# A change to a kernel

A Trainium2 kernel in Tile for eight cores. Each change is traced through the code before it is run; then its result is given, and at the end why.

## The inputs

From the reference program:

~~~python
D_MODEL = 1024
BATCH = 1
SEQ = 256
DEPTH = 2
D_MIX = D_MODEL
N_ATTN_HEADS = 8
HEAD_DIM = 64
D_ATTN = N_ATTN_HEADS * HEAD_DIM
D_LRU = D_MIX - D_ATTN
N_LRU_BLOCKS = 8
LRU_BLOCK = D_LRU // N_LRU_BLOCKS
CONV_WIDTH = 4
LRU_C = 8.0
DILATED_PATTERNS = ((128, 1), (512, 4), (2048, 16))
N_BUCKETS = 32
MAX_DISTANCE = 2048
D_IN = 3 * D_ATTN + 2 * D_LRU
D_FF_DENSE = 2816
N_EXPERTS = 8
TOP_K = 2
D_FF_EXPERT = 3584
N_DENSE = (DEPTH + 1) // 2
N_MOE = DEPTH // 2
DEEPNORM_ALPHA = (2.0 * DEPTH) ** 0.25
DEEPNORM_BETA = (8.0 * DEPTH) ** -0.25
LN_EPS = 1e-5
RMS_EPS = 1e-6
NEG_INF = -1e30
kernel_name = 'hybrid_rglru_dilated_attn_moe'
f32 = jnp.float32
_drawn_inputs = setup_float32
def setup_float32(seed: int = 0) -> dict:
    key = jax.random.key(0)
    ks = jax.random.split(key, 24)
    nrm = lambda k, shape, scale: jax.random.normal(k, shape, f32) * scale
    a0 = jax.random.uniform(ks[9], (DEPTH, D_LRU), f32, minval=0.9, maxval=0.999)
    s0 = a0 ** (1.0 / LRU_C)
    return {
        'x': nrm(ks[0], (BATCH, SEQ, D_MODEL), 1.0),
        'w_in': nrm(ks[1], (DEPTH, D_MODEL, D_IN), D_MODEL ** -0.5),
        'conv_w': nrm(ks[2], (DEPTH, CONV_WIDTH, 1, D_LRU), CONV_WIDTH ** -0.5),
        'conv_b': nrm(ks[3], (DEPTH, D_LRU), 0.01),
        'w_a': nrm(ks[4], (DEPTH, N_LRU_BLOCKS, LRU_BLOCK, LRU_BLOCK), LRU_BLOCK ** -0.5),
        'b_a': nrm(ks[5], (DEPTH, D_LRU), 0.01),
        'w_x': nrm(ks[6], (DEPTH, N_LRU_BLOCKS, LRU_BLOCK, LRU_BLOCK), LRU_BLOCK ** -0.5),
        'b_x': nrm(ks[7], (DEPTH, D_LRU), 0.01),
        'lru_lambda': jnp.log(s0) - jnp.log1p(-s0),
        'rel_bias': nrm(ks[8], (N_BUCKETS, N_ATTN_HEADS), 0.5),
        'g_attn': 1.0 + nrm(ks[10], (DEPTH, D_ATTN), 0.02),
        'g_lru': 1.0 + nrm(ks[11], (DEPTH, D_LRU), 0.02),
        'w_out': nrm(ks[12], (DEPTH, D_MIX, D_MODEL), D_MIX ** -0.5 * DEEPNORM_BETA),
        'ln1_g': 1.0 + nrm(ks[13], (DEPTH, D_MODEL), 0.02),
        'ln1_b': nrm(ks[14], (DEPTH, D_MODEL), 0.01),
        'ln2_g': 1.0 + nrm(ks[15], (DEPTH, D_MODEL), 0.02),
        'ln2_b': nrm(ks[16], (DEPTH, D_MODEL), 0.01),
        'ffn_w_gate': nrm(ks[17], (N_DENSE, D_MODEL, D_FF_DENSE), D_MODEL ** -0.5),
        'ffn_w_up': nrm(ks[18], (N_DENSE, D_MODEL, D_FF_DENSE), D_MODEL ** -0.5),
        'ffn_w_down': nrm(ks[19], (N_DENSE, D_FF_DENSE, D_MODEL), D_FF_DENSE ** -0.5 * DEEPNORM_BETA),
        'router_w': nrm(ks[20], (N_MOE, D_MODEL, N_EXPERTS), D_MODEL ** -0.5),
        'moe_w_gate': nrm(ks[21], (N_MOE, N_EXPERTS, D_MODEL, D_FF_EXPERT), D_MODEL ** -0.5),
        'moe_w_up': nrm(ks[22], (N_MOE, N_EXPERTS, D_MODEL, D_FF_EXPERT), D_MODEL ** -0.5),
        'moe_w_down': nrm(ks[23], (N_MOE, N_EXPERTS, D_FF_EXPERT, D_MODEL), D_FF_EXPERT ** -0.5 * DEEPNORM_BETA),
    }
def setup_float32(seed=0):
    import zlib
    import numpy as np
    out = dict(_drawn_inputs(seed))
    spreads = {}
    factors = {'b_a': 22.949, 'b_x': 8.0, 'g_attn': 6.386, 'g_lru': 11.953}
    for name, (base, spread) in spreads.items():
        noise = np.random.default_rng([zlib.crc32(name.encode()), seed]).standard_normal(out[name].shape)
        drawn = base * np.exp(spread * noise) if base else spread * noise
        out[name] = __import__('jax').numpy.asarray(drawn.astype(out[name].dtype))
    for name, factor in factors.items():
        out[name] = (out[name] * factor).astype(out[name].dtype)
    return out
def setup_inputs():
    return {k: jnp.asarray(v).astype(jnp.bfloat16) for k, v in setup_float32(0).items()}
~~~

## The kernel

This version passes the check below. Parts that the changes do not touch are left out, as marked.

~~~python
import numpy as np
import ml_dtypes
import concourse.bass as bass
from concourse import mybir
BF = mybir.dt.bfloat16
F32 = mybir.dt.float32
AF = mybir.ActivationFunctionType
OP = mybir.AluOpType
AX = mybir.AxisListType
M8 = ("core_a", "core_b", "hbm")
G = [list(range(8))]
ALPHA = 4.0 ** 0.25
FS = 352
ES = 448
def input_shard_spec():
    return {
        "conv_w": (None, None, None, M8),
        "conv_b": (None, M8),
        "w_a": (None, M8, None, None),
        "b_a": (None, M8),
        "w_x": (None, M8, None, None),
        "b_x": (None, M8),
# ... lines 23 to 32 left out
def _bucket(d):
    max_exact = 16
    dd = np.maximum(d, 1).astype(np.float32)
    large = max_exact + (np.log(dd / max_exact) / np.log(2048 / max_exact) * 16).astype(np.int32)
    large = np.minimum(large, 31)
    return np.where(d < max_exact, d, large).astype(np.int32)
# ... lines 39 to 49 left out
    big = np.zeros((128, 1152), np.float32)
# ... lines 51 to 61 left out
    return dict(big=big.astype(bf), sel=_sel().astype(bf))
def _sel():
    s = np.zeros((16, 256))
    s[0::2, :128] = 1 / 512
    s[1::2, 128:] = 1 / 512
    return s
def kernel(tc, ins, outs):
    nc = tc.nc
    V, S, P, T, SY = nc.vector, nc.scalar, nc.gpsimd, nc.tensor, nc.sync
# ... lines 71 to 74 left out
    L = slice(64, 128)
    H = slice(0, 64)
    with tc.sbuf_pool(name="keep", bufs=1) as kp, \
            tc.tile_pool(name="slots", bufs=6) as sp, \
            tc.psum_pool(name="ps", bufs=1) as pp, \
            tc.tile_pool(name="dr", bufs=1, space=bass.MemoryType.DRAM) as dp:
        def bank(i, dt=F32):
            n = 512 if dt == F32 else 1024
            return pp.tile([128, n], dt, name=f"bk{i}", tag=f"b{i}")
        def tl(shape, dt, tag, bufs=1):
            return kp.tile(shape, dt, name=tag, tag=tag, bufs=bufs)
        def slot():
            return sp.tile([128, 11264], BF, name="slot", tag="slot")
        def big():
            return tl([128, 5120], BF, "big", 2)
        def coll(*pairs):
            with tc.collective(replica_groups=G, shared_outs=[o for o, _, _ in pairs], sems=len(pairs)) as cc:
                incs = [cc.remote_dma_broadcast_einops(o, i, remote_sem=m, **kw) for m, (o, i, kw) in zip(cc.sems, pairs)]
                for m, n, (o, _, _) in zip(cc.sems, incs, pairs):
                    cc.wait_inc(m, n, acquire=[o])
        def halves(fn):
            return fn(V, slice(0, 5)), fn(P, slice(5, 8))
# ... lines 97 to 99 left out
        cb_ = kp.tile([128, 1152], BF, name="cb_")
        S.dma_start(out=cb_[:], in_=dram(cd["big"]))
        ident, meanc, ones, tri = (cb_[:, i * 128:(i + 1) * 128] for i in range(4))
        ohc, ind = cb_[0:34, 512:896], cb_[:, 896:898]
        wz = kp.tile([128, 512], BF, name="wz")
        V.memset(wz[:], 0.0)
        def warmup(n, src=None, b=7):
            src = wz[:] if src is None else src
            t = bank(b)
            for _ in range(n):
                T.matmul(t[:, 0:src.free_size()], lhsT=wz[:, 0:128], rhs=src, start=True, stop=True)
# ... lines 111 to 121 left out
        def after(d_, dep):
            if dep is not None:
                tc.add_manual_dep(d_.ins, dep.ins.name, mybir.DependencyInfo(mybir.DependencyClass.Sync, mybir.DependencyReason.DATA))
        def load_wi(l, dep=None):
            s_ = ins["w_in"][l].rearrange("(k p) (b c) -> p k b c", p=128, c=512)
            for n in (3, 4, 0, 1, 2):
                after(SY.dma_start(out=wi[l][n], in_=s_[:, :, n, bass.ds(pid * 64, 64)]), dep)
        def load_wo(l, dep=None):
            s_ = ins["w_out"][l].rearrange("(h r c) d -> h c r d", h=2, r=8)
            for h in range(2):
                after(SY.dma_start(out=wo[l][64 * h:64 * h + 64], in_=s_[h]), dep)
        load_wi(0)
        rb = kp.tile([34, 1], BF, name="rb")
        V.memset(rb[:], 1.0)
        S.dma_start(out=rb[0:32], in_=ins["rel_bias"][:, :])
        prm = kp.tile([18, 128], BF, name="prm")
        V.memset(prm[:], 0.0)
        P.dma_start(out=prm[0:8, 0:64], in_=ins["conv_w"].rearrange("l k o c -> (l k o) c"))
        for j, k in enumerate(("conv_b", "b_a", "b_x", "lru_lambda")):
            P.dma_start(out=prm[8 + 2 * j:10 + 2 * j, 0:64], in_=ins[k][:, :])
        S.dma_start(out=prm[16:18, 0:64], in_=ins["g_attn"][:, bass.ds(pid * 64, 64)])
        S.dma_start(out=prm[16:18, 64:128], in_=ins["g_lru"][:, bass.ds(pid * 64, 64)])
        wax = []
        for l in range(2):
            w = kp.tile([64, 2, 64], BF, name=f"wax{l}")
# ... lines 147 to 149 left out
        prl = kp.tile([64, 128], BF, name="prl")
        for j, k in enumerate(("ln1_g", "ln1_b", "ln2_g", "ln2_b")):
            P.dma_start(out=prl[16 * j:16 * j + 16, :], in_=ins[k].rearrange("l (r c) -> (l r) c", c=128))
        sel = kp.tile([16, 256], BF, name="sel")
        P.dma_start(out=sel[:], in_=dram(cd["sel"]))
# ... lines 155 to 158 left out
        V.tensor_tensor(out=rr[:, 1], in0=b6[0:1, 0:384], in1=rr[:, 0], op=OP.subtract)
        rrd = dp.tile([2, 384], BF, name="rrd")
# ... lines 161 to 164 left out
        toep = kp.tile([128, 256], F32, name="toep")
        rw = kp.tile([128, 8, 8], BF, name="rw")
        P.dma_start(out=rw[:], in_=ins["router_w"][0].rearrange("(k p) e -> p k e", p=128))
# ... lines 168 to 170 left out
        pieces = []
        def add_piece(dst, src_):
            pieces.append((dst, src_))
        for wt, nm in ((fg, "ffn_w_gate"), (fu, "ffn_w_up")):
# ... lines 175 to 179 left out
        wsl = {}
        def expert_pieces(e, t, gu=True, down=True):
            gu_ = t[:, 0:7168].rearrange("p (k f) -> p k f", k=8)
            dn = t[:, 7168:11264].rearrange("p (k d) -> p k d", k=4)
            wsl[e] = (gu_, dn, t)
            if gu:
                for m, nm in ((0, "moe_w_gate"), (448, "moe_w_up")):
                    s_ = ins[nm][0, e].rearrange("(k p) f -> p k f", p=128)
                    for k in (0, 4):
                        add_piece(gu_[:, k:k + 4, m:m + 448], s_[:, k:k + 4])
            if down:
                s_ = ins["moe_w_down"][0, e]
                add_piece(dn[:, 0:2], s_[0:256].rearrange("(k p) d -> p k d", p=128))
                add_piece(dn[:, 2], s_[256:384])
                add_piece(dn[0:64, 3], s_[384:448])
        def issue(n, dep=None):
            for _ in range(min(n, len(pieces))):
                dst, s_ = pieces.pop(0)
                after(SY.dma_start(out=dst, in_=s_), dep)
        eps6 = kp.tile([128, 1], F32, name="eps6")
        V.memset(eps6[:], 1e-6)
        pr = kp.tile([128, 18], F32, name="pr")
        lnp = kp.tile([128, 64], F32, name="lnp")
        lru = kp.tile([128, 8, 2], F32, name="lru")
        warm = kp.tile([128, 2], F32, name="warm")
        gl2 = kp.tile([128, 2], F32, name="gl2")
# ... lines 206 to 236 left out
        def layernorm(l, which, z):
# ... lines 238 to 261 left out
            return xn, xb, zs[:].rearrange("p k a t -> p (k a t)"), xd
        def gather_x(xb):
            xa = tl([128, 8, 8, 32], BF, "xa", 2)
            coll((xa[:], xb[:], dict(repeat="R p k t -> S p k R t")))
            return xa
        def mixer(l, rhs, tok, xown, nstream):
            w = wi[l]
            ug, qk, vv = bank(0), bank(1), bank(2)
# ... lines 270 to 315 left out
            S.activation(th[:, 1], ri[H, 256:512], AF.Tanh, bias=lru[H, 2, l:l + 1], scale=0.5)
            P.tensor_tensor(out=av[H, 2], in0=av[H, 0], in1=av[H, 0], op=OP.mult)
            P.tensor_scalar(out=gl[L, 0], in0=gl[L, 0], scalar1=0.044715, scalar2=1.0, op0=OP.mult, op1=OP.add)
            V.tensor_tensor(out=gl[L, 0], in0=gl[L, 0], in1=gp, op=OP.mult)
            S.activation(gl[L, 1], gl[L, 0], AF.Tanh, scale=0.7978845608028654)
            S.activation(pe[:, 0:128], sm[:, 0:128], AF.Exp, bias=mx[:, 0:1], accum_out=ls[:, 0:1])
            last = S.activation(pe[:, 128:384], sm[:, 128:384], AF.Exp, bias=mx[:, 1:2], accum_out=ls[:, 1:2])
            S.activation(warm[L, 0:1], gl[L, 1, 0:1], AF.Sqrt, scale=0.0, bias=ls[L, 1:2])
            V.scalar_tensor_tensor(out=av[H, 2], in0=av[H, 2], scalar=1.0, in1=av[H, 1], op0=OP.add, op1=OP.mult)
            V.tensor_scalar(out=av[H, 2], in0=av[H, 2], scalar1=0.0, scalar2=-0.25, op0=OP.min, op1=OP.mult)
            V.scalar_tensor_tensor(out=av[H, 1], in0=th[:, 1], scalar=1.0, in1=ub[:], op0=OP.add, op1=OP.mult)
            S.activation(av[H, 2], av[H, 2], AF.Sqrt)
            rl = tl([128, 2], F32, "rl")
            V.reciprocal(rl[:], ls[:])
            V.tensor_copy(v[:], vv[:, 0:128].rearrange("p (a c) -> p a c", a=2))
            dg = tl([128, 2, 128], BF, "q")
            for a in range(2):
                V.tensor_scalar(out=dg[:, a], in0=ident, scalar1=rl[:, a:a + 1], scalar2=None, op0=OP.mult)
            pt = bank(5)
            for j in range(3):
                T.matmul(pt[:, j * 128:(j + 1) * 128], lhsT=pe[:, j * 128:(j + 1) * 128], rhs=dg[:, min(j, 1)], start=True, stop=True)
            pts = tl([128, 384], BF, "pts")
            V.scalar_tensor_tensor(out=gl[L, 2], in0=gl[L, 1], scalar=1.0, in1=gp, op0=OP.add, op1=OP.mult)
            S.copy(pts[:], pt[:, 0:384])
            ob = bank(6)
            T.matmul(ob[0:64, 0:256], lhsT=v[:, 0, :], rhs=pts[:, 0:256], start=True, stop=False, skip_group_check=True)
            T.matmul(ob[0:64, 128:256], lhsT=v[:, 1, :], rhs=pts[:, 256:384], start=False, stop=True, skip_group_check=True)
            y = tl([128, 256], BF, "y")
            sq = tl([128, 256], BF, "sq")
            V.tensor_tensor(out=av[H, 1], in0=av[H, 1], in1=av[H, 2], op=OP.mult)
            V.tensor_tensor_scan(av[L, 3], av[H, 0], av[H, 1], 0.0, OP.mult, OP.add)
            S.activation(y[H, :], ob[0:64, 0:256], AF.Copy, scale=pr[0:64, 16 + l:17 + l])
            S.activation(sq[H], ob[0:64, 0:256], AF.Square)
            yl = V.scalar_tensor_tensor(out=y[L, :], in0=gl[L, 2], scalar=gl2[L, l:l + 1], in1=av[L, 3], op0=OP.mult, op1=OP.mult)
            V.tensor_tensor(out=gl[L, 0], in0=gl[L, 2], in1=av[L, 3], op=OP.mult)
            S.activation(sq[L], gl[L, 0], AF.Square, scale=0.5)
            b = bank(7)
            T.matmul(b[0:2, 0:256], lhsT=ind, rhs=sq[:], start=True, stop=True)
            ssq = tl([2, 256], BF, "ssq")
            lo = S.copy(ssq[:], b[0:2, 0:256])
            issue(nstream[0], yl)
            ya = tl([128, 8, 256], BF, "ya")
            sa = tl([16, 32], BF, "sa")
            coll((ya[:], y[:], dict(repeat="R p f -> S p R f")),
                 (sa[:], ssq[:].rearrange("p (s t) -> p s t", s=8), dict(rearrange="R p S f -> S (R p) f")))
            warmup(10, sq[:])
            ab = bank(0)
            bb2 = bank(1)
            first = None
            for r_ in range(8):
                mm = T.matmul(ab[:, 0:256], lhsT=wo[l][0:64, r_, :], rhs=ya[0:64, r_, :], start=(r_ == 0), stop=(r_ == 7))
                first = first or mm
                T.matmul(bb2[:, 0:256], lhsT=wo[l][L, r_, :], rhs=ya[L, r_, :], start=(r_ == 0), stop=(r_ == 7))
            mt = tl([128, 8, 2, 32], BF, "mt")
            V.tensor_copy(mt[:, :, 0, :], ab[:, 0:256].rearrange("p (s t) -> p s t", s=8))
            lo = S.copy(mt[:, :, 1, :], bb2[:, 0:256].rearrange("p (s t) -> p s t", s=8))
            ma = tl([128, 8, 2, 32], BF, "ma")
            if l == 1:
                expert_pieces(5, sb_)
            issue(nstream[1], lo)
            coll((ma[:], mt[:], dict(rearrange="R p S h t -> S p R h t")))
            warmup(8, mt[:].rearrange("p s h t -> p (s h t)"), b=3)
            sb = bank(2)
            for h in range(2):
                T.matmul(sb[:, h * 32:(h + 1) * 32], lhsT=sel[:, h * 128:(h + 1) * 128], rhs=sa[:], start=True, stop=True)
            rs = tl([128, 2, 32], F32, "rs")
            S.activation(rs[:], sb[:, 0:64].rearrange("p (a t) -> p a t", a=2), AF.Sqrt, bias=eps6[:])
            V.reciprocal(rs[:], rs[:])
            xs = tl([128, 8, 32], F32, "xs")
            S.mul(xs[:], xown[:], ALPHA)
            z = tl([128, 8, 32], F32, "z")
            z2 = tl([128, 8, 32], F32, "uc")
            row = lambda h, k: rs[:, h:h + 1].to_broadcast([128, k.stop - k.start, 32])
            fz, _ = halves(lambda E, k: E.tensor_tensor(out=z[:, k], in0=ma[:, k, 0], in1=row(0, k), op=OP.mult))
            halves(lambda E, k: E.tensor_tensor(out=z2[:, k], in0=ma[:, k, 1], in1=row(1, k), op=OP.mult))
            halves(lambda E, k: E.tensor_tensor(out=z[:, k], in0=z[:, k], in1=xs[:, k], op=OP.add))
            halves(lambda E, k: E.tensor_tensor(out=z[:, k], in0=z[:, k], in1=z2[:, k], op=OP.add))
            return layernorm(l, 0, z)
        est = [slot() for _ in range(4)]
        for t in est + [sa_, sb_]:
# ... lines 396 to 398 left out
        est += [sa_, sb_]
        rhs0 = lambda k: xT0[:, k, :]
        tok0 = lambda k, a: xT0[:, k, a * 128:(a + 1) * 128]
        load_wo(0)
        issue(8, xc)
        xn, xb, zs, xd = mixer(0, rhs0, tok0, xo, (2, 4))
        load_wi(1, xd)
        load_wo(1, xd)
        issue(4, xd)
        xa = gather_x(xb)
        warmup(10, zs)
        h = tl([128, 3, 256], BF, "sm")
        FT = [(0, 128), (128, 128), (256, 96)]
        first = None
        fb = [bank(i) for i in range(3)]
        th = tl([128, 3, 256], F32, "gl")
        for m, wt in enumerate((fg, fu)):
            for i, (f0, fn) in enumerate(FT):
                for k in range(8):
                    mm = T.matmul(fb[i][0:fn, m * 256:(m + 1) * 256], lhsT=wt[:, k, f0:f0 + fn], rhs=xa[:, k], start=(k == 0), stop=(k == 7))
                    first = first or mm
                if m == 0:
                    S.activation(th[0:fn, i], fb[i][0:fn, 0:256], AF.Tanh, scale=0.5)
                    V.scalar_tensor_tensor(out=th[0:fn, i], in0=th[0:fn, i], scalar=1.0, in1=fb[i][0:fn, 0:256], op0=OP.add, op1=OP.mult)
                else:
                    V.tensor_tensor(out=h[0:fn, i], in0=th[0:fn, i], in1=fb[i][0:fn, 256:512], op=OP.mult)
        S.activation(warm[0:64, 0:1], th[0:64, 2, 0:1], AF.Sqrt, scale=0.0)
        yT = big()[:, 0:2048].rearrange("p (s d t) -> p s d t", s=8, d=8)
        yb = [bank(3 + d) for d in range(4)]
        for i, (f0, fn) in enumerate(FT):
            for d in range(8):
                T.matmul(yb[d // 2][:, (d % 2) * 256:(d % 2 + 1) * 256], lhsT=fd[0:fn, i, d * 128:(d + 1) * 128], rhs=h[0:fn, i],
                         start=(i == 0 and d % 2 == 0), stop=(i == 2), skip_group_check=True)
        for d in range(4):
            lo = (V.tensor_copy if d % 2 else S.copy)(yT[:, :, 2 * d:2 * d + 2, :].rearrange("p s d t -> p d s t"), yb[d][:, 0:512].rearrange("p (d s t) -> p d s t", d=2, s=8))
        yr = big()[:, 0:2048].rearrange("p (r f) -> p r f", r=8)
        expert_pieces(4, sa_)
        issue(5, lo)
        coll((yr, yT.rearrange("p s d t -> p s (d t)"), dict(rearrange="R p S f -> S p R f")))
        warmup(8, yT[:, 7].rearrange("p d t -> p (d t)"))
        xs = tl([128, 8, 32], F32, "xs")
        S.mul(xs[:], xn[:], ALPHA)
        b = bank(0)
        first = None
        for r_ in range(8):
            mm = T.matmul(b[:, 0:256], lhsT=ident, rhs=yr[:, r_, :], start=(r_ == 0), stop=(r_ == 7))
            first = first or mm
        z = tl([128, 8, 32], F32, "z")
        V.scalar_tensor_tensor(out=z[:].rearrange("p k t -> p (k t)"), in0=b[:, 0:256], scalar=0.5, in1=xs[:].rearrange("p k t -> p (k t)"), op0=OP.mult, op1=OP.add)
        xn, xb, zs, xd = layernorm(0, 1, z)
        S.activation(warm[0:64, 0:1], xb[0:64, 0, 0:1], AF.Exp, scale=0.0)
        issue(9, xd)
        xa = gather_x(xb)
        warmup(9, zs)
        rhs1 = lambda k, xa=xa: xa[:, k]
        tok1 = lambda k, a, xa=xa: xa[:, k, a * 4:(a + 1) * 4].rearrange("p r t -> p (r t)")
        xn, xb, zs, xd = mixer(1, rhs1, tok1, xn, (2, 5))
        otok = tl([32, 1024], BF, "otok")
        def to_tokens(dst, xb):
            bs = [bank(0, BF), bank(1, BF)]
            for k in range(8):
                T.transpose(bs[k // 4][0:32, (k % 4) * 128:(k % 4 + 1) * 128], xb[:, k, :], ident)
            V.tensor_copy(dst[:, 0:512], bs[0][0:32, 0:512])
            S.copy(dst[:, 512:1024], bs[1][0:32, 0:512])
        to_tokens(otok, xb)
        rwf = kp.tile([128, 8, 8], F32, name="rwf")
        P.tensor_copy(rwf[:], rw[:])
        lb = bank(5)
        for k in range(8):
            T.matmul(lb[0:32, 0:8], lhsT=xn[:, k, :], rhs=rwf[:, k, :], start=(k == 0), stop=(k == 7))
        lg = kp.tile([32, 8], F32, name="lg")
        V.tensor_copy(lg[:], lb[0:32, 0:8])
        t8 = kp.tile([32, 8], F32, name="t8")
        ex = kp.tile([32, 8], F32, name="ex")
        rt1 = kp.tile([32, 16], BF, name="rt1")
        den = kp.tile([32, 2], F32, name="den")
        zz = kp.tile([32, 8], F32, name="zz")
        V.memset(zz[:], 0.0)
        V.max(t8[:], lg[:])
        sl = kp.tile([32, 8], F32, name="sl")
        V.tensor_scalar(out=sl[:], in0=lg[:], scalar1=t8[:, 1:2], scalar2=None, op0=OP.is_ge)
        V.tensor_copy(rt1[:, 0:8], sl[:])
        cs = kp.tile([32, 8], F32, name="cs")
        V.tensor_tensor_scan(cs[:], sl[:], zz[:], 0.0, OP.add, OP.add)
        V.tensor_tensor(out=rt1[:, 8:16], in0=cs[:], in1=sl[:], op=OP.subtract)
        xg = tl([128, 2, 1024], BF, "xtok")
        rt = kp.tile([128, 2, 16], BF, name="rt")
        tok_pat = dict(repeat="R (a t) d -> S (R t) a d", sizes=dict(a=2))
        coll((xg[:], otok[:], tok_pat), (rt[:], rt1[:], tok_pat))
        MB = [bank(i) for i in range(4)]
        for _ in range(3):
            for t in MB:
                T.matmul(t[:], lhsT=wz[:, 0:128], rhs=zs, start=True, stop=True)
        V.tensor_scalar(out=den[:, 1:2], in0=t8[:, 0:1], scalar1=-1.0, scalar2=None, op0=OP.mult)
        S.activation(ex[:], lg[:], AF.Exp, bias=den[:, 1:2])
        V.tensor_tensor(out=ex[:], in0=ex[:], in1=sl[:], op=OP.mult)
        V.tensor_reduce(out=den[:, 0:1], in_=ex[:], axis=AX.X, op=OP.add)
        V.reciprocal(den[:, 0:1], den[:, 0:1])
        cm1 = kp.tile([32, 8], BF, name="cm1")
        lo = V.tensor_scalar(out=cm1[:], in0=ex[:], scalar1=den[:, 0:1], scalar2=None, op0=OP.mult)
        S.activation(warm[0:32, 0:1], ex[:, 0:1], AF.Silu, scale=0.0)
        rc = kp.tile([128, 2, 8], BF, name="rc")
        issue(40, lo)
        coll((rc[:], cm1[:], tok_pat))
        iota = tl([128, 512], F32, "th")
        P.iota(iota[:], pattern=[[1, 512]], base=1, channel_multiplier=0, allow_small_or_imprecise_dtypes=True)
        b2 = bank(7)
        for a in range(2):
            T.matmul(b2[0:1, 0:16], lhsT=ones[:, 0:1], rhs=rt[:, a, 0:16], start=(a == 0), stop=(a == 1))
        ci = kp.tile([1, 32], mybir.dt.int32, name="ci")
        V.tensor_copy(ci[:, 0:16], b2[0:1, 0:16])
        b = bank(6)
        pos = b[:, 0:16].rearrange("p (a e) -> p a e", a=2)
        T.matmul(pos, lhsT=tri, rhs=rt[:, :, 0:8], start=True, stop=False, skip_group_check=True)
        T.matmul(pos[:, 1], lhsT=ones, rhs=rt[:, 0, 0:8], start=False, stop=False, skip_group_check=True)
        for a in range(2):
            T.matmul(pos, lhsT=ones, rhs=rt[:, a, 8:16].unsqueeze(1).to_broadcast([128, 2, 8]), start=False, stop=(a == 1), skip_group_check=True)
        ps1 = kp.tile([128, 2, 8], F32, name="ps1")
        V.scalar_tensor_tensor(out=ps1[:], in0=pos, scalar=1.0, in1=rt[:, :, 0:8], op0=OP.add, op1=OP.mult)
        p8 = kp.tile([128, 2, 8], F32, name="p8")
        for a in range(2):
            V.max(p8[:, a], ps1[:, a])
        pmt = tl([128, 2, 2, 512], BF, "ya")
        pm, pt_ = pmt[:, 0], pmt[:, 1]
        xsel = big()[:].rearrange("p (k j) -> p k j", k=8)
        P.memset(xsel[:, :, 512:640], 0.0)
        def onehot(c0, c1, engines):
            for a in range(2):
                engines[a].tensor_scalar(out=pt_[:, a, c0:c1], in0=iota[:, c0:c1], scalar1=p8[:, a, 0:1], scalar2=None, op0=OP.is_equal)
                V.scalar_tensor_tensor(out=pm[:, a, c0:c1], in0=iota[:, c0:c1], scalar=p8[:, a, 1:2], in1=pt_[:, a, c0:c1], op0=OP.is_equal, op1=OP.add)
        def gather(c):
            for hh in range(2):
                b = MB[4 + 2 * (c % 2) + hh]
                for k in range(4):
                    for a in range(2):
                        T.matmul(b[:, k * 128:(k + 1) * 128], lhsT=xg[:, a, (hh * 4 + k) * 128:(hh * 4 + k + 1) * 128], rhs=pm[:, a, c * 128:(c + 1) * 128], start=(a == 0), stop=(a == 1))
                (V.tensor_copy if hh else S.copy)(xsel[:, hh * 4:hh * 4 + 4, c * 128:(c + 1) * 128], b[:, 0:512].rearrange("p (k j) -> p k j", k=4))
        for _ in range(4):
            T.matmul(MB[3][:], lhsT=wz[:, 0:128], rhs=xg[:, 0, 0:512], start=True, stop=True)
        onehot(0, 128, (V, V))
        MB += [bank(i) for i in range(4, 8)]
        gather(0)
        onehot(128, 512, (P, P))
        yT = big()[:].rearrange("p (k j) -> p k j", k=8)
        cf = kp.tile([1, 32], F32, name="cf")
        P.tensor_copy(cf[:, 0:16], ci[:, 0:16])
        P.tensor_scalar(out=cf[:, 16:24], in0=cf[:, 0:8], scalar1=-128.0, scalar2=None, op0=OP.add)
        P.tensor_tensor(out=cf[:, 16:24], in0=cf[:, 16:24], in1=cf[:, 8:16], op=OP.add)
        P.tensor_scalar(out=cf[:, 16:24], in0=cf[:, 16:24], scalar1=0.0, scalar2=None, op0=OP.max)
        V.tensor_reduce(out=cf[:, 24:25], in_=cf[:, 0:8], axis=AX.X, op=OP.max)
        ci2 = kp.tile([1, 32], mybir.dt.int32, name="ci2")
        P.tensor_copy(ci2[:, 0:25], cf[:, 0:25])
        ENG = [mybir.EngineType.PE, mybir.EngineType.Activation, mybir.EngineType.DVE]
        ENGD = ENG + [mybir.EngineType.SP, mybir.EngineType.Pool]
        def val(i, mx=512, engines=ENG):
            return nc.values_load(ci2[0:1, i:i + 1], engines=engines, min_val=0, max_val=mx)
        def start(e):
            if e in (0, 8):
                return 64 * e
            return nc.values_load(ci[0:1, 8 + e:9 + e], engines=ENG + [mybir.EngineType.Pool], min_val=0, max_val=512,
                                  skip_runtime_bounds_check_because="a start is a sum of 0/1 selections, two for each of 256 tokens")
        par = [0]
        hes = [kp.tile([128, 4, 128], BF, name=f"he{i}") for i in range(3)]
        for t in hes:
            P.memset(t[64:128, 3], 0.0)
        def cols(win, n):
            return slice(win, win + n) if isinstance(win, int) else bass.ds(win, n)
        def sized(n, body):
            if n is None:
                body(128)
                return
            with tc.If(n > 64) as c:
                body(128)
            with c.Else():
                body(64)
        def up(e, win, n=None):
            gu_, dn, _ = wsl[e]
            o = par[0] % 3
            par[0] += 1
            g, u = MB[2 * o], MB[2 * o + 1]
            if e == 0:
                xw = xsel[:, :, 0:128]
            else:
                xw = tl([128, 8, 128], BF, ("gl", "otok")[par[0] % 2])
                P.tensor_copy(xw[:], xsel[:, :, cols(win, 128)])
            def body(w):
                for i in range(7):
                    t, c = (g, i) if i < 4 else (u, i - 4)
                    for k in range(8):
                        T.matmul(t[:, c * 128:c * 128 + w], lhsT=gu_[:, k, i * 128:(i + 1) * 128], rhs=xw[:, k, 0:w], start=(k == 0), stop=(k == 7))
            sized(n, body)
            sg = tl([128, 4, 128], F32, "xa", 2)
            he = hes[o]
            g = g[:].rearrange("p (i n) -> p i n", i=4)
            u = u[:].rearrange("p (i n) -> p i n", i=4)
            S.activation(sg[:, 0:3], g[:, 0:3], AF.Silu)
            S.activation(sg[0:64, 3], g[0:64, 3], AF.Silu)
            V.tensor_tensor(out=he[0:64, 0], in0=sg[0:64, 0], in1=g[64:128, 3], op=OP.mult)
            V.tensor_tensor(out=he[64:128, 0:3], in0=sg[64:128, 0:3], in1=u[0:64, 0:3], op=OP.mult)
            V.tensor_tensor(out=he[0:64, 1:4], in0=sg[0:64, 1:4], in1=u[64:128, 0:3], op=OP.mult)
            return (he,)
        def down(e, win, he):
            gu_, dn, _ = wsl[e]
            bs = MB[6:8]
            for d in range(8):
                for i in range(4):
                    T.matmul(bs[d // 4][:, d % 4 * 128:(d % 4 + 1) * 128], lhsT=dn[:, i, d * 128:(d + 1) * 128], rhs=he[:, i, :], start=(i == 0), stop=(i == 3))
            for hh in range(2):
                S.copy(yT[:, hh * 4:hh * 4 + 4, cols(win, 128)], bs[hh][:].rearrange("p (k j) -> p k j", k=4))
        def overflow(flag):
            with tc.If(flag > 128, preferred_fallthrough_block=False):
                for e in (2, 3, 4, 5, 6, 7, 0, 1):
                    n = val(e, engines=ENGD)
                    with tc.If(n > 128, preferred_fallthrough_block=False):
                        if e < 2:
                            expert_pieces(e, wsl[2 + e][2])
                            issue(40)
                        win = val(16 + e, 384, ENG + [mybir.EngineType.Pool])
                        down(e, win, *up(e, win))
        prev = []
        for e in range(8):
            win, nxt = (start(0), start(1)) if e == 0 else (nxt, start(e + 1))
            n = nxt - win
            cur = (e, win) + up(e, win, n)
            if e == 0:
                for c in range(1, 4):
                    gather(c)
            prev.append(cur)
            if e >= 2:
                down(*prev.pop(0))
            if e < 2:
                expert_pieces(6 + e, est[e], down=False)
            if e in (2, 3):
                expert_pieces(4 + e, est[e - 2], gu=False)
            issue(40)
            if e == 2:
                eq = kp.tile([128, 4, 8], F32, name="eq")
                cw_ = kp.tile([128, 4], F32, name="cw_")
                wcm = tl([128, 2, 1024], BF, "av")
                wm = wcm[:, 0].rearrange("p (a j) -> p a j", a=2)
                cm = wcm[:, 1].rearrange("p (j t) -> p j t", j=4)
                for a in range(2):
                    for s in range(2):
                        i = a * 2 + s
                        V.scalar_tensor_tensor(out=eq[:, i], in0=ps1[:, a], scalar=p8[:, a, s:s + 1], in1=rc[:, a], op0=OP.is_equal, op1=OP.mult)
                        V.tensor_reduce(out=cw_[:, i:i + 1], in_=eq[:, i], axis=AX.X, op=OP.add)
                    V.tensor_scalar(out=pt_[:, a], in0=iota[:], scalar1=p8[:, a, 0:1], scalar2=cw_[:, 2 * a:2 * a + 1], op0=OP.is_equal, op1=OP.mult)
                    V.tensor_scalar(out=wm[:, a], in0=iota[:], scalar1=p8[:, a, 1:2], scalar2=cw_[:, 2 * a + 1:2 * a + 2], op0=OP.is_equal, op1=OP.mult)
                    P.tensor_tensor(out=wm[:, a], in0=wm[:, a], in1=pt_[:, a], op=OP.add)
                for a in range(2):
                    b = MB[6 + a]
                    for j in range(4):
                        T.matmul(b[:, j * 128:(j + 1) * 128], lhsT=wm[:, a, j * 128:(j + 1) * 128], rhs=ident, start=True, stop=True)
                    V.tensor_copy(cm[:, :, a * 128:(a + 1) * 128], b[:].rearrange("p (j t) -> p j t", j=4))
        for c in prev:
            down(*c)
        overflow(val(24, engines=ENGD))
        S.activation(warm[0:64, 0:1], yT[0:64, 0, 0:1], AF.Sqrt, scale=0.0)
        yr = big()[:, 0:4096].rearrange("p (r j) -> p r j", r=8)
        coll(*[(yr[:, :, c:c + 256], yT[:, :, c:c + 256], dict(rearrange="R p S f -> S p R f")) for c in (0, 256)])
        warmup(1, yT[:, 0, 0:512], b=1)
        b = bank(0)
        ys = tl([128, 4, 128], BF, "uc")
        for j in range(4):
            for r_ in range(8):
                T.matmul(b[:, j * 128:(j + 1) * 128], lhsT=yr[:, r_, j * 128:(j + 1) * 128], rhs=ident, start=(r_ == 0), stop=(r_ == 7))
        V.tensor_copy(ys[:], b[:, 0:512].rearrange("p (j d) -> p j d", j=4))
        b = bank(1)
        for j in range(4):
            T.matmul(b[:, 0:256], lhsT=ys[:, j], rhs=cm[:, j], start=(j == 0), stop=(j == 3))
        ft = kp.tile([128, 8, 2, 16], BF, name="ft")
        V.tensor_copy(ft[:].rearrange("p s a t -> p a s t"), b[:, 0:256].rearrange("p (a s t) -> p a s t", a=2, s=8))
        fa = kp.tile([128, 8, 32], BF, name="fa")
        coll((fa[:], ft[:].rearrange("p s a t -> p s (a t)"), dict(rearrange="R p S f -> S p R f")))
        z = tl([128, 8, 32], F32, "z")
        V.scalar_tensor_tensor(out=z[:], in0=xn[:], scalar=ALPHA, in1=fa[:], op0=OP.mult, op1=OP.add)
        xn, xb, zs, xd = layernorm(1, 1, z)
        ot = tl([32, 1024], BF, "otok")
        to_tokens(ot, xb)
        oa = sa_[0:32, 0:8192].rearrange("p (r d) -> p r d", r=8)
        coll((oa, ot[:], dict(repeat="R p f -> S p R f")))
        SY.dma_start(out=out[0].rearrange("(r p) d -> p r d", r=8), in_=oa)
~~~

## The check

Each version is built for the chip and then run in the instruction-level simulator with its race detector on. The run must end, and the outputs must be finite and agree with the reference within bounds. A version can fail by a data race, a semaphore race, a deadlock, NaN or inf, wrong values, a read of memory that it has not written, or a refusal by the build. The simulator fills memory that was never written with NaN and refuses most reads of bytes that still belong to an earlier tile. Tile gives a tile its slot at its first write; tiles of one tag take their slots in the order in which the code first writes them, while other ready work may be reordered; a deadlock over slots is found when the kernel is built.

## Change 1, to the kernel above

~~~diff
--- before.py
+++ after.py
@@ -452,7 +452,7 @@
         warmup(9, zs)
         rhs1 = lambda k, xa=xa: xa[:, k]
         tok1 = lambda k, a, xa=xa: xa[:, k, a * 4:(a + 1) * 4].rearrange("p r t -> p (r t)")
-        xn, xb, zs, xd = mixer(1, rhs1, tok1, xn, (2, 5))
+        xn, xb, zs, xd = mixer(1, rhs1, tok1, xn, (2, 4))
         otok = tl([32, 1024], BF, "otok")
         def to_tokens(dst, xb):
             bs = [bank(0, BF), bank(1, BF)]
@@ -500,6 +500,8 @@
         rc = kp.tile([128, 2, 8], BF, name="rc")
         issue(40, lo)
         coll((rc[:], cm1[:], tok_pat))
+        rcf = kp.tile([128, 2, 8], F32, name="rcf")
+        V.tensor_copy(rcf[:], rc[:])
         iota = tl([128, 512], F32, "th")
         P.iota(iota[:], pattern=[[1, 512]], base=1, channel_multiplier=0, allow_small_or_imprecise_dtypes=True)
         b2 = bank(7)
@@ -513,11 +515,20 @@
         T.matmul(pos[:, 1], lhsT=ones, rhs=rt[:, 0, 0:8], start=False, stop=False, skip_group_check=True)
         for a in range(2):
             T.matmul(pos, lhsT=ones, rhs=rt[:, a, 8:16].unsqueeze(1).to_broadcast([128, 2, 8]), start=False, stop=(a == 1), skip_group_check=True)
+        pin = b[:, 16:32].rearrange("p (a e) -> p a e", a=2)
+        T.matmul(pin, lhsT=tri, rhs=rt[:, :, 0:8], start=True, stop=False, skip_group_check=True)
+        T.matmul(pin[:, 1], lhsT=ones, rhs=rt[:, 0, 0:8], start=False, stop=True, skip_group_check=True)
+        for a in range(2):
+            T.matmul(b[:, 32:40], lhsT=ones, rhs=rt[:, a, 0:8], start=(a == 0), stop=(a == 1), skip_group_check=True)
         ps1 = kp.tile([128, 2, 8], F32, name="ps1")
         V.scalar_tensor_tensor(out=ps1[:], in0=pos, scalar=1.0, in1=rt[:, :, 0:8], op0=OP.add, op1=OP.mult)
         p8 = kp.tile([128, 2, 8], F32, name="p8")
         for a in range(2):
             V.max(p8[:, a], ps1[:, a])
+        pe1 = kp.tile([128, 2, 8], F32, name="pe1")
+        V.scalar_tensor_tensor(out=pe1[:], in0=pin, scalar=1.0, in1=rt[:, :, 0:8], op0=OP.add, op1=OP.mult)
+        cnt = kp.tile([128, 8], F32, name="cnt")
+        V.tensor_copy(cnt[:], b[:, 32:40])
         pmt = tl([128, 2, 2, 512], BF, "ya")
         pm, pt_ = pmt[:, 0], pmt[:, 1]
         xsel = big()[:].rearrange("p (k j) -> p k j", k=8)
@@ -539,7 +550,6 @@
         MB += [bank(i) for i in range(4, 8)]
         gather(0)
         onehot(128, 512, (P, P))
-        yT = big()[:].rearrange("p (k j) -> p k j", k=8)
         cf = kp.tile([1, 32], F32, name="cf")
         P.tensor_copy(cf[:, 0:16], ci[:, 0:16])
         P.tensor_scalar(out=cf[:, 16:24], in0=cf[:, 0:8], scalar1=-128.0, scalar2=None, op0=OP.add)
@@ -555,9 +565,11 @@
         def start(e):
             if e in (0, 8):
                 return 64 * e
-            return nc.values_load(ci[0:1, 8 + e:9 + e], engines=ENG + [mybir.EngineType.Pool], min_val=0, max_val=512,
+            return nc.values_load(ci[0:1, 8 + e:9 + e], engines=[mybir.EngineType.PE, mybir.EngineType.DVE], min_val=0, max_val=512,
                                   skip_runtime_bounds_check_because="a start is a sum of 0/1 selections, two for each of 256 tokens")
         par = [0]
+        sgs = tl([128, 2, 4, 128], F32, "xa", 2)
+        tmp = tl([128, 1024], F32, "xa", 2)
         hes = [kp.tile([128, 4, 128], BF, name=f"he{i}") for i in range(3)]
         for t in hes:
             P.memset(t[64:128, 3], 0.0)
@@ -571,7 +583,7 @@
                 body(128)
             with c.Else():
                 body(64)
-        def up(e, win, n=None):
+        def up(e, win, n=None, mid=None):
             gu_, dn, _ = wsl[e]
             o = par[0] % 3
             par[0] += 1
@@ -580,14 +592,21 @@
                 xw = xsel[:, :, 0:128]
             else:
                 xw = tl([128, 8, 128], BF, ("gl", "otok")[par[0] % 2])
-                P.tensor_copy(xw[:], xsel[:, :, cols(win, 128)])
-            def body(w):
-                for i in range(7):
-                    t, c = (g, i) if i < 4 else (u, i - 4)
-                    for k in range(8):
-                        T.matmul(t[:, c * 128:c * 128 + w], lhsT=gu_[:, k, i * 128:(i + 1) * 128], rhs=xw[:, k, 0:w], start=(k == 0), stop=(k == 7))
-            sized(n, body)
-            sg = tl([128, 4, 128], F32, "xa", 2)
+                V.tensor_copy(xw[:], xsel[:, :, cols(win, 128)])
+            def body(i0, i1):
+                def run(w):
+                    for i in range(i0, i1):
+                        t, c = (g, i) if i < 4 else (u, i - 4)
+                        for k in range(8):
+                            T.matmul(t[:, c * 128:c * 128 + w], lhsT=gu_[:, k, i * 128:(i + 1) * 128], rhs=xw[:, k, 0:w], start=(k == 0), stop=(k == 7))
+                return run
+            if mid is None:
+                sized(n, body(0, 7))
+            else:
+                sized(n, body(0, 4))
+                mid()
+                sized(n, body(4, 7))
+            sg = sgs[:, par[0] % 2]
             he = hes[o]
             g = g[:].rearrange("p (i n) -> p i n", i=4)
             u = u[:].rearrange("p (i n) -> p i n", i=4)
@@ -597,78 +616,113 @@
             V.tensor_tensor(out=he[64:128, 0:3], in0=sg[64:128, 0:3], in1=u[0:64, 0:3], op=OP.mult)
             V.tensor_tensor(out=he[0:64, 1:4], in0=sg[0:64, 1:4], in1=u[64:128, 0:3], op=OP.mult)
             return (he,)
-        def down(e, win, he):
+        yb2 = big()
+        ysum = yb2[:, 4096:5120].rearrange("p (e d) -> p e d", e=8)
+        cme = tl([128, 8, 256], BF, "av")
+        t4 = tmp[:, 0:512].rearrange("p (k d) -> p k d", k=4)
+        t2 = tmp[:, 512:768].rearrange("p (k d) -> p k d", k=2)
+        acc = tmp[:, 768:1024]
+        def down(e, he, dst):
             gu_, dn, _ = wsl[e]
-            bs = MB[6:8]
-            for d in range(8):
+            for hh in range(2):
                 for i in range(4):
-                    T.matmul(bs[d // 4][:, d % 4 * 128:(d % 4 + 1) * 128], lhsT=dn[:, i, d * 128:(d + 1) * 128], rhs=he[:, i, :], start=(i == 0), stop=(i == 3))
-            for hh in range(2):
-                S.copy(yT[:, hh * 4:hh * 4 + 4, cols(win, 128)], bs[hh][:].rearrange("p (k j) -> p k j", k=4))
+                    T.matmul(MB[6 + hh][:], lhsT=he[:, i, :], rhs=dn[:, i, hh * 512:(hh + 1) * 512], start=(i == 0), stop=(i == 3))
+                (V.tensor_copy if hh else S.copy)(dst[:, hh * 512:(hh + 1) * 512], MB[6 + hh][:])
+        def presum(src, dst):
+            V.tensor_tensor(out=t4, in0=src[:, 0:4], in1=src[:, 4:8], op=OP.add)
+            V.tensor_tensor(out=t2, in0=t4[:, 0:2], in1=t4[:, 2:4], op=OP.add)
+            V.tensor_tensor(out=dst, in0=t2[:, 0], in1=t2[:, 1], op=OP.add)
+        def weigh(wm, pl, e):
+            for a in range(2):
+                (V, P)[a].tensor_scalar(out=wm[:, a], in0=iota[:, 0:128], scalar1=pl[:, a, e:e + 1], scalar2=rcf[:, a, e:e + 1], op0=OP.is_equal, op1=OP.mult)
+        PAT = dict(rearrange="R p S f -> S p R f")
+        sl8 = lambda t: t.rearrange("p (s f) -> p s f", s=8)
         def overflow(flag):
             with tc.If(flag > 128, preferred_fallthrough_block=False):
+                po = kp.tile([128, 2, 8], F32, name="po")
+                far = kp.tile([128, 2, 8], F32, name="far")
+                V.tensor_scalar(out=far[:], in0=pe1[:], scalar1=128.5, scalar2=None, op0=OP.is_gt)
+                for a in range(2):
+                    V.scalar_tensor_tensor(out=po[:, a], in0=pe1[:, a], scalar=128.0, in1=cnt[:], op0=OP.add, op1=OP.subtract)
+                V.tensor_tensor(out=po[:], in0=po[:], in1=far[:], op=OP.mult)
                 for e in (2, 3, 4, 5, 6, 7, 0, 1):
                     n = val(e, engines=ENGD)
                     with tc.If(n > 128, preferred_fallthrough_block=False):
                         if e < 2:
                             expert_pieces(e, wsl[2 + e][2])
                             issue(40)
-                        win = val(16 + e, 384, ENG + [mybir.EngineType.Pool])
-                        down(e, win, *up(e, win))
+                        win = val(16 + e, 384, [mybir.EngineType.PE, mybir.EngineType.DVE])
+                        he, = up(e, win)
+                        yt = tl([128, 1024], BF, "ya")
+                        yr_ = tl([128, 1024], BF, "xtok")
+                        down(e, he, yt)
+                        coll((sl8(yr_[:]), sl8(yt[:]), PAT))
+                        wm = tl([128, 2, 128], BF, "gl")
+                        weigh(wm, po, e)
+                        for a in range(2):
+                            T.matmul(MB[6][:, a * 128:(a + 1) * 128], lhsT=wm[:, a], rhs=ident, start=True, stop=True)
+                        c2 = tl([128, 256], BF, "otok")
+                        V.tensor_copy(c2[:], MB[6][:, 0:256])
+                        s2 = kp.tile([128, 128], BF, name="s2", tag="q")
+                        presum(sl8(yr_[:]), s2[:])
+                        T.matmul(MB[7][:, 0:256], lhsT=s2[:], rhs=c2[:], start=True, stop=True)
+                        V.tensor_tensor(out=acc, in0=acc, in1=MB[7][:, 0:256], op=OP.add)
+        def exchange(g):
+            coll(*[(sl8(yrs[g % 2][:, w]), sl8(yts[g % 2][:, w]), PAT) for w in range(2)])
+        def sums(g):
+            for w in range(2):
+                presum(sl8(yrs[g % 2][:, w]), ysum[:, 2 * g + w])
+        yrs = [yb2[:, 2048 * i:2048 * (i + 1)].rearrange("p (w f) -> p w f", w=2) for i in range(2)]
+        yts = [None, None]
         prev = []
         for e in range(8):
             win, nxt = (start(0), start(1)) if e == 0 else (nxt, start(e + 1))
             n = nxt - win
-            cur = (e, win) + up(e, win, n)
-            if e == 0:
+            def mid():
                 for c in range(1, 4):
                     gather(c)
-            prev.append(cur)
-            if e >= 2:
-                down(*prev.pop(0))
+            prev.append(up(e, win, n, mid if e == 0 else None)[0])
+            if e == 1:
+                yts = [tl([128, 2, 1024], BF, "ya"), tl([128, 2, 1024], BF, "xtok")]
             if e < 2:
                 expert_pieces(6 + e, est[e], down=False)
+            if e >= 2:
+                down(e - 2, prev[e - 2], yts[(e - 2) // 2 % 2][:, e % 2])
+            if e in (3, 5, 7):
+                exchange((e - 3) // 2)
             if e in (2, 3):
                 expert_pieces(4 + e, est[e - 2], gu=False)
             issue(40)
-            if e == 2:
-                eq = kp.tile([128, 4, 8], F32, name="eq")
-                cw_ = kp.tile([128, 4], F32, name="cw_")
-                wcm = tl([128, 2, 1024], BF, "av")
-                wm = wcm[:, 0].rearrange("p (a j) -> p a j", a=2)
-                cm = wcm[:, 1].rearrange("p (j t) -> p j t", j=4)
-                for a in range(2):
-                    for s in range(2):
-                        i = a * 2 + s
-                        V.scalar_tensor_tensor(out=eq[:, i], in0=ps1[:, a], scalar=p8[:, a, s:s + 1], in1=rc[:, a], op0=OP.is_equal, op1=OP.mult)
-                        V.tensor_reduce(out=cw_[:, i:i + 1], in_=eq[:, i], axis=AX.X, op=OP.add)
-                    V.tensor_scalar(out=pt_[:, a], in0=iota[:], scalar1=p8[:, a, 0:1], scalar2=cw_[:, 2 * a:2 * a + 1], op0=OP.is_equal, op1=OP.mult)
-                    V.tensor_scalar(out=wm[:, a], in0=iota[:], scalar1=p8[:, a, 1:2], scalar2=cw_[:, 2 * a + 1:2 * a + 2], op0=OP.is_equal, op1=OP.mult)
-                    P.tensor_tensor(out=wm[:, a], in0=wm[:, a], in1=pt_[:, a], op=OP.add)
-                for a in range(2):
-                    b = MB[6 + a]
-                    for j in range(4):
-                        T.matmul(b[:, j * 128:(j + 1) * 128], lhsT=wm[:, a, j * 128:(j + 1) * 128], rhs=ident, start=True, stop=True)
-                    V.tensor_copy(cm[:, :, a * 128:(a + 1) * 128], b[:].rearrange("p (j t) -> p j t", j=4))
-        for c in prev:
-            down(*c)
+            if e in (2, 3):
+                for q in range(2):
+                    wmq = tl([128, 2, 2, 128], BF, "ma")
+                    e0 = (e - 2) * 4 + q * 2
+                    for x_ in range(2):
+                        weigh(wmq[:, x_], pe1, e0 + x_)
+                    for x_ in range(2):
+                        for a in range(2):
+                            T.matmul(MB[6 + q][:, x_ * 256 + a * 128:x_ * 256 + (a + 1) * 128], lhsT=wmq[:, x_, a], rhs=ident, start=True, stop=True)
+                    V.tensor_copy(cme[:, e0:e0 + 2], MB[6 + q][:].rearrange("p (e t) -> p e t", e=2))
+            if e in (5, 7):
+                sums((e - 5) // 2)
+        for e in (6, 7):
+            down(e, prev[e], yts[1][:, e % 2])
+        exchange(3)
+        sums(2)
+        fb = MB[0]
+        for e in range(6):
+            T.matmul(fb[:, 0:256], lhsT=ysum[:, e], rhs=cme[:, e], start=(e == 0), stop=(e == 5))
+        V.tensor_copy(acc, fb[:, 0:256])
         overflow(val(24, engines=ENGD))
-        S.activation(warm[0:64, 0:1], yT[0:64, 0, 0:1], AF.Sqrt, scale=0.0)
-        yr = big()[:, 0:4096].rearrange("p (r j) -> p r j", r=8)
-        coll(*[(yr[:, :, c:c + 256], yT[:, :, c:c + 256], dict(rearrange="R p S f -> S p R f")) for c in (0, 256)])
-        warmup(1, yT[:, 0, 0:512], b=1)
-        b = bank(0)
-        ys = tl([128, 4, 128], BF, "uc")
-        for j in range(4):
-            for r_ in range(8):
-                T.matmul(b[:, j * 128:(j + 1) * 128], lhsT=yr[:, r_, j * 128:(j + 1) * 128], rhs=ident, start=(r_ == 0), stop=(r_ == 7))
-        V.tensor_copy(ys[:], b[:, 0:512].rearrange("p (j d) -> p j d", j=4))
-        b = bank(1)
-        for j in range(4):
-            T.matmul(b[:, 0:256], lhsT=ys[:, j], rhs=cm[:, j], start=(j == 0), stop=(j == 3))
+        sums(3)
+        fb = MB[1]
+        for e in (6, 7):
+            T.matmul(fb[:, 0:256], lhsT=ysum[:, e], rhs=cme[:, e], start=(e == 6), stop=(e == 7))
         ft = kp.tile([128, 8, 2, 16], BF, name="ft")
-        V.tensor_copy(ft[:].rearrange("p s a t -> p a s t"), b[:, 0:256].rearrange("p (a s t) -> p a s t", a=2, s=8))
-        fa = kp.tile([128, 8, 32], BF, name="fa")
+        V.tensor_tensor(out=ft[:].rearrange("p s a t -> p a s t"), in0=fb[:, 0:256].rearrange("p (a s t) -> p a s t", a=2, s=8),
+                        in1=acc.rearrange("p (a s t) -> p a s t", a=2, s=8), op=OP.add)
+        S.activation(warm[0:64, 0:1], ysum[0:64, 7, 0:1], AF.Sqrt, scale=0.0)
+        fa = tl([128, 8, 32], BF, "mt")
         coll((fa[:], ft[:].rearrange("p s a t -> p s (a t)"), dict(rearrange="R p S f -> S p R f")))
         z = tl([128, 8, 32], F32, "z")
         V.scalar_tensor_tensor(out=z[:], in0=xn[:], scalar=ALPHA, in1=fa[:], op0=OP.mult, op1=OP.add)
~~~

### Trace

Step 1. The hunks, in order.
- `mixer(1, ..., (2, 4))`: one weight piece fewer is issued inside mixer 1.
- `rcf`: an F32 copy of `rc`.
- `pin` (bank 6, columns 16:32) and the counts (columns 32:40), then `pe1` and `cnt`.
- The old `yT = big()` goes.
- `start(e)` loads on PE and DVE only.
- `sgs` and `tmp` take tag "xa" (2 bufs). `up` gains `mid`, and the `xw` copy moves from P to V.
- `yb2 = big()` holds `yrs` and `ysum`. `cme` takes tag "av". `down` is transposed. `presum` and `weigh` are new.
- `overflow` contains its own exchange and weighted sum.
- The expert loop gets `yts` (tags "ya", "xtok"), `exchange`, `sums` and `wmq` (tag "ma").
- The tail uses `fb`, `acc`, `ft`, and `fa` (tag "mt").

Step 2. Does the piece count matter? `pieces.pop(0)` leaves one more entry, and `issue(40, lo)` drains it before the expert loop. Expert 5's data is traced before `up(5)` reads it. No bytes are missed.

Step 3. Bank 6. The `pos` group ends with `stop=(a == 1)`. Then `pin` with `start=True` clears the whole bank's bits, but `pos` is already complete and its data stays. The Trainium skill (PSUM page) says `first_mm` clears bits, not data, and that PE matmuls land in program order. `pin[:, 1]` with `start=False` finds its bits set and adds. The count group `b[:, 32:40]` starts last and clears bits nobody needs again. The widths 0:16, 16:32 and 32:40 are disjoint. The V reads follow all these writes within one tile, so the dependency on the bank orders them. The later `MB += [bank(i) for i in range(4, 8)]` takes bank 6 after `pe1` and `cnt` have read it.

Step 4. Values of `pe1`. `pin` is `tri` plus the ones term for a=1, the same as `pos` without the expert offset, so `pe1` is the 1-based place inside the expert and 0 where not selected. `iota` starts at 1, so 0 never matches. Places above 128 do not match `iota[:, 0:128]`. Both scalars in `weigh` are F32 (`pe1` and `rcf`), which meets the equal-dtype rule. P touches only SBUF there.

Step 5. Tag "xa". An old `xa` is 8·8·32·2 = 4096 bytes, `sgs` is 2·4·128·4 = 4096 and `tmp` is 1024·4 = 4096. `sgs` is first written in `up(0)`, and `tmp` in `sums(0)` at e=5. That is the order of declaration. Both older `xa` tiles are finished. Could another "xa" request arrive while both live? None is printed before the final `acc` read; `layernorm` is partly unseen and runs after it. No cycle appears.

Step 6. Tag "big". The printed sequence is FFN `yT`, FFN `yr`, `xsel`, `yb2`, over two slots. `yb2` takes the slot of the FFN `yr`. Its regions are 0:2048, 2048:4096 and 4096:5120, which fill 5120 exactly.

Step 7. Tags "ya" and "xtok". `yts[0]` replaces `pmt`, whose last readers are the matmuls of `gather(3)` in `mid` at e=0; the old e=2 use of `pt_` is removed. `yts[1]` replaces `xg`, also last read there. `yts[0]` is first written by `down(0)` at e=2, `yts[1]` by `down(2)` at e=4. Each is 4096 bytes, as are the earlier tiles. Closed by the deletion of the `eq` block.

Step 8. Run of the expert loop.
- e=0: `up(0)` on MB[0], MB[1]; `mid` runs `gather(1..3)` on MB[6], MB[7], then MB[4], MB[5], then MB[6], MB[7]. There is no overlap with MB[0] or MB[1].
- e=2: `up(2)` uses MB[4], MB[5] and `hes[2]`; `down(0)` reads `hes[0]` and writes `yts[0][:, 0]`.
- e=3: `up(3)` writes `hes[0]`, after `down(0)`; `down(1)` fills `yts[0][:, 1]`; `exchange(0)`.
- e=5: `down(3)`, `exchange(1)` from `yts[1]`, `sums(0)`.
- e=7: `down(5)`, `exchange(2)` from `yts[0]` into `yrs[0]`, `sums(1)`.
- After: `down(6)` and `down(7)` into `yts[1]`, `exchange(3)`, `sums(2)`.

Does `exchange(2)` overwrite a peer's `yrs[0]` before it is summed? `sums(0)` is traced at e=5, before it. The collective names the destination in `shared_outs`, and its ready signals cover the local readers as in the other calls of `coll`. `exchange` reads `yts` through its closure, so the list bound at e=1 is the one used.

Step 9. Partial widths. For n <= 64, columns 64:128 of g and u are old. MB[0..3] were filled over 512 columns by the `zs` matmuls, and MB[4], MB[5] by `gather`. The bytes are written and finite. The stale columns become token rows j >= n in `down`, and `cme` holds zero for those j. `sg[64:128, 3]` is never read. In `he`, `[64:128, 3]` is zeroed, and `dn[64:128, 3]` was already a full-partition operand; its initialisation is in partly hidden lines (396 to 398) and untouched.

Step 10. Transposed `down`. `lhsT=he[:, i, :]` is [128 features, 128 tokens] and `rhs` is [128, 512], so the output [128, 512] F32 is one bank. `sl8` splits d into 8 slices of 128, and core S receives [j, R, 128]. `presum` goes 8 to 4 to 2 to 1. The `fb` matmul contracts over j and gives [d slice, 256 tokens] ordered (a, s, t), matching `ft`. The former code summed the same terms.

Step 11. `cme`. e=2 builds experts 0 to 3 and e=3 builds 4 to 7: `e0` = 0, 2, 4, 6. `wmq` is 1024 bytes, as `ma` is. Each bank gets four separate start/stop groups of 128 columns. All eight are written before `fb` reads them. `cme` is 4096 bytes in "av", the size of the removed `wcm`.

Step 12. Registers. Who uses `win` now? Only the V copy, with PE using n. The P copy and the dynamic S copy are gone, so PE and DVE suffice. The window's largest start is 512 and 512 + 128 = 640, inside `xsel`. The blocks in `sized` hold only matmuls, and earlier SP lacked the value too.

Step 13. Weight slots. The gate/up pieces for expert 6 follow `up(0)`, and its down pieces at e=2 follow `down(0)`, which still reads `dn` of `est[0]`. The same holds for expert 7.

Step 14. `overflow`. The counts come from gathered `rt`, so all cores branch alike and the exchange inside has all its peers. The window starts at place n−128, giving row pe1 + 128 − cnt, and `far` drops places already done. `xw` alternates "otok" and "gl"; `wm` in "gl" and `c2` in "otok" come after the up matmuls. `yt` and `yr_` follow the last reads of `yts`, since `exchange(3)` precedes. Whether the builder accepts a collective inside `tc.If` is something the Trainium skill does not say; the engine list `ENGD` covers all five engines. It remains the residual risk.

Step 15. Tail. `acc` is copied from MB[0], V adds MB[7] when overflow runs, and `ft` takes one PSUM input (MB[1]) and one SBUF input, which is legal. `sums(3)` precedes the second group and the warm Sqrt read of `ysum[0:64, 7]`. `fa` needs 512 bytes in the 1024 of "mt". The `kp` additions (`rcf`, `pe1`, `cnt`, `po`, `far`) are 288 bytes, against 656 removed.

Step 16. Weighing. No printed line yields a failure. The riskiest new access is the remote rewrite of `yrs[0]` by `exchange(2)`, closed by `sums(0)` at e=5 together with `shared_outs` in `coll`. Next is the collective under a condition, where a refusal or semaphore trouble would arise if anywhere. The forecast is a pass.

Verdict before the run: it passes the check (chance of passing: 73 in 100).

### Result

The version passed the check.

## Why change 1 passed

A near version was refused by the build:

~~~text
ValueError: Not enough space for pool "slots" with 132 kb per partition, max_allocated=0 in MemoryType.SB. There was 127.625 kb per partition left
Pool allocated at kernel.py:90
~~~

From that version to this one (the hunks that bear on the fault; 3 others are left out):

~~~diff
--- before.py
+++ after.py
@@ -569,4 +569,6 @@
                                   skip_runtime_bounds_check_because="a start is a sum of 0/1 selections, two for each of 256 tokens")
         par = [0]
+        sgs = tl([128, 2, 4, 128], F32, "xa", 2)
+        tmp = tl([128, 1024], F32, "xa", 2)
         hes = [kp.tile([128, 4, 128], BF, name=f"he{i}") for i in range(3)]
         for t in hes:
@@ -618,7 +620,7 @@
         ysum = yb2[:, 4096:5120].rearrange("p (e d) -> p e d", e=8)
         cme = tl([128, 8, 256], BF, "av")
-        acc = kp.tile([128, 256], F32, name="acc")
-        t4 = kp.tile([128, 4, 128], F32, name="t4")
-        t2 = kp.tile([128, 2, 128], F32, name="t2")
+        t4 = tmp[:, 0:512].rearrange("p (k d) -> p k d", k=4)
+        t2 = tmp[:, 512:768].rearrange("p (k d) -> p k d", k=2)
+        acc = tmp[:, 768:1024]
         def down(e, he, dst):
             gu_, dn, _ = wsl[e]
@@ -662,8 +664,8 @@
                         c2 = tl([128, 256], BF, "otok")
                         V.tensor_copy(c2[:], MB[6][:, 0:256])
-                        s2 = kp.tile([128, 128], BF, name="s2", tag="s2")
+                        s2 = kp.tile([128, 128], BF, name="s2", tag="q")
                         presum(sl8(yr_[:]), s2[:])
                         T.matmul(MB[7][:, 0:256], lhsT=s2[:], rhs=c2[:], start=True, stop=True)
-                        V.tensor_tensor(out=acc[:], in0=acc[:], in1=MB[7][:, 0:256], op=OP.add)
+                        V.tensor_tensor(out=acc, in0=acc, in1=MB[7][:, 0:256], op=OP.add)
         def exchange(g):
             coll(*[(sl8(yrs[g % 2][:, w]), sl8(yts[g % 2][:, w]), PAT) for w in range(2)])
@@ -719,7 +721,7 @@
         ft = kp.tile([128, 8, 2, 16], BF, name="ft")
         V.tensor_tensor(out=ft[:].rearrange("p s a t -> p a s t"), in0=fb[:, 0:256].rearrange("p (a s t) -> p a s t", a=2, s=8),
-                        in1=acc[:].rearrange("p (a s t) -> p a s t", a=2, s=8), op=OP.add)
+                        in1=acc.rearrange("p (a s t) -> p a s t", a=2, s=8), op=OP.add)
         S.activation(warm[0:64, 0:1], ysum[0:64, 7, 0:1], AF.Sqrt, scale=0.0)
-        fa = kp.tile([128, 8, 32], BF, name="fa")
+        fa = tl([128, 8, 32], BF, "mt")
         coll((fa[:], ft[:].rearrange("p s a t -> p s (a t)"), dict(rearrange="R p S f -> S p R f")))
         z = tl([128, 8, 32], F32, "z")
~~~

The tightest place is SBUF space. The rule comes from the build message: the pool "slots" needs 132 kb per partition, which is six tiles of 11264·2 = 22528 bytes, and only 127.625 kb were left. The near version was therefore 4.375 KiB (4480 bytes) short.

It kept its own tiles for `acc` (1024 bytes), `t4` (2048), `t2` (1024), `s2` under tag "s2" (256) and `fa` (512), 4864 bytes together. Here `tmp = tl([128, 1024], F32, "xa", 2)` holds the first three in a 4096-byte slot. "xa" already had two such slots, because the gathered `xa` tile is 8·8·32·2 = 4096 bytes. `sgs` takes the other slot, both halves of the former rotating 2048-byte `sg`. `s2` fits the 512 bytes of "q" and `fa` the 1024 of "mt". That leaves 4864 − 4480 = 384 bytes.

Sharing is safe in order. `tmp` is first written in `sums(0)`, long after the last matmul on the gathered `xa`. Inside it, 0:512, 512:768 and 768:1024 are disjoint, so the later `presum` of `sums(3)` leaves `acc` intact. `yrs[0]` is summed by `sums(0)` at e=5, before `exchange(2)` at e=7 rewrites it.

On a chip. No chip run of this version is shown, and a pass in the simulator leaves that open.

The trace in hindsight. The forecast was right. Step 15 decided the space question: 64 + 64 + 32 + 64 + 64 = 288 bytes added, 128 + 16 + 512 = 656 removed. Step 5 showed `sgs` and `tmp` at 4096 bytes each, the size of the old tile. The trace never mentioned `s2` under "q", one of the differences from the near version, and ranked space below the exchange and the conditional collective. Step 8's "ready signals cover the local readers" was a guess about the builder. Steps 5 and 9 touched left-out lines (`layernorm`, 396 to 398). The result shows that the build accepts a collective inside `tc.If`; whether that arm ran is not shown.

To carry over. When a change adds working tiles beside a pool that nearly fills SBUF, add up each new tag in bytes against what is removed, and check that every reused tag is already at least as large and free in time.
